# A change to a kernel

A Trainium2 kernel in Tile for eight cores. Each change is traced through the code before it is run; then its result is given, and at the end why.

## The inputs

From the reference program:

~~~python
D_MODEL = 1024
BATCH = 1
SEQ = 512
DEPTH = 2
CTX_LEN = 256
GRID_W = 64
EPS = 1e-6
D_CONV = 512
CONV_WIDTH = 31
GLA_HEADS = 4
GLA_DK = 64
GLA_DV = 128
GLA_QK = GLA_HEADS * GLA_DK
GLA_V = GLA_HEADS * GLA_DV
GLA_RANK = 16
GLA_GATE_NORM = 16.0
GLA_CHUNK = 64
ATT_HEADS = 8
ATT_KV_HEADS = 2
ATT_GROUP = ATT_HEADS // ATT_KV_HEADS
ATT_HD = 64
ATT_Q = ATT_HEADS * ATT_HD
ATT_KV = ATT_KV_HEADS * ATT_HD
ATT_BLOCK = 128
ROPE_AXIS_DIM = ATT_HD // 2
ROPE_THETA = 10000.0
IN_SPLITS = (D_CONV, D_CONV, D_CONV,
             GLA_QK, GLA_QK, GLA_V, GLA_V, GLA_RANK, GLA_RANK,
             ATT_Q, ATT_KV, ATT_KV, ATT_Q,
             D_MODEL, D_MODEL, D_MODEL)
N_IN = sum(IN_SPLITS)
kernel_name = 'hybrid_flow_block'
_drawn_inputs = setup_float32
def setup_float32(seed: int = 0) -> dict:
    key = jax.random.key(0)
    ks = jax.random.split(key, 22)
    def nrm(k, shape, s):
        return jax.random.normal(k, shape, jnp.float32) * s
    return {
        'x': nrm(ks[0], (BATCH, SEQ, D_MODEL), 1.0),
        'c': nrm(ks[1], (BATCH, D_MODEL), 1.0),
        'ctx': nrm(ks[2], (BATCH, CTX_LEN, D_MODEL), 1.0),
        'c_ctx': nrm(ks[3], (D_MODEL,), 1.0),
        'norm_g': 1.0 + nrm(ks[4], (DEPTH, D_MODEL), 0.02),
        'w_mod': nrm(ks[5], (DEPTH, D_MODEL, 3 * D_MODEL), 0.5 * D_MODEL ** -0.5),
        'b_mod': nrm(ks[6], (DEPTH, 3 * D_MODEL), 0.01),
        'w_in': nrm(ks[7], (DEPTH, D_MODEL, N_IN), D_MODEL ** -0.5),
        'b_in': nrm(ks[8], (DEPTH, N_IN), 0.01),
        'conv_dw_w': nrm(ks[9], (DEPTH, CONV_WIDTH, D_CONV), CONV_WIDTH ** -0.5),
        'conv_dw_b': nrm(ks[10], (DEPTH, D_CONV), 0.01),
        'conv_ln_g': 1.0 + nrm(ks[11], (DEPTH, D_CONV), 0.02),
        'conv_ln_b': nrm(ks[12], (DEPTH, D_CONV), 0.01),
        'w_conv_out': nrm(ks[13], (DEPTH, D_CONV, D_MODEL), D_CONV ** -0.5),
        'gla_w_gate': nrm(ks[14], (DEPTH, 2, GLA_RANK, GLA_QK), GLA_RANK ** -0.5),
        'gla_b_gate': nrm(ks[15], (DEPTH, 2, GLA_QK), 0.1),
        'gla_norm_g': 1.0 + nrm(ks[16], (DEPTH, GLA_DV), 0.02),
        'w_gla_out': nrm(ks[17], (DEPTH, GLA_V, D_MODEL), GLA_V ** -0.5),
        'q_norm_g': 1.0 + nrm(ks[18], (DEPTH, ATT_HD), 0.02),
        'k_norm_g': 1.0 + nrm(ks[19], (DEPTH, ATT_HD), 0.02),
        'w_attn_out': nrm(ks[20], (DEPTH, ATT_Q, D_MODEL), ATT_Q ** -0.5),
        'w_out': nrm(ks[21], (DEPTH, D_MODEL, D_MODEL), D_MODEL ** -0.5),
    }
def setup_float32(seed=0):
    import zlib
    import numpy as np
    out = dict(_drawn_inputs(seed))
    spreads = {}
    factors = {'ctx': 2.929,
     'c_ctx': 3.007,
     'norm_g': 8.0,
     'b_mod': 6.623,
     'b_in': 8.0,
     'conv_dw_b': 8.0,
     'conv_ln_g': 8.0,
     'conv_ln_b': 8.0,
     'gla_b_gate': 8.0,
     'gla_norm_g': 8.0,
     'q_norm_g': 8.0,
     'k_norm_g': 8.0}
    for name, (base, spread) in spreads.items():
        noise = np.random.default_rng([zlib.crc32(name.encode()), seed]).standard_normal(out[name].shape)
        drawn = base * np.exp(spread * noise) if base else spread * noise
        out[name] = jnp.asarray(drawn.astype(out[name].dtype))
    for name, factor in factors.items():
        out[name] = (out[name] * factor).astype(out[name].dtype)
    return out
def setup_inputs():
    return {k: jnp.asarray(v).astype(jnp.bfloat16) for k, v in setup_float32(0).items()}
~~~

## The kernel

This version passes the check below. Parts that the changes do not touch are left out, as marked.

~~~python
import ml_dtypes
import numpy as np
import concourse.bass as bass
from concourse import mybir
BF = mybir.dt.bfloat16
FH = mybir.dt.float16
F32 = mybir.dt.float32
ACT = mybir.ActivationFunctionType
OP = mybir.AluOpType
AX = mybir.AxisListType
P = 128
NC_ = 8
D = 1024
KT = 8
TX = 512
TC = 256
T = TX + TC
EPS = 1e-6
GROUPS = [list(range(8))]
C_QK, C_V, C_CONV, C_GATE, C_AG, C_Q, C_K, C_M = 0, 128, 256, 384, 512, 640, 768, 896
NCOL = 1280
R_B = 32
R_QKG, R_GNG, R_LNG, R_LNB, R_DWB = 52, 54, 56, 64, 72
A8 = ("core_a", "core_b", "hbm")
A4 = ("core_a", "core_b")
def input_shard_spec():
    return {
        "w_mod": (None, None, A8),
        "b_mod": (None, A8),
        "conv_dw_w": (None, None, A8),
        "conv_dw_b": (None, A8),
        "gla_w_gate": (None, None, None, A4),
        "gla_b_gate": (None, None, A4),
    }
def _tables():
# ... lines 36 to 38 left out
    same = (j // 64) == (i // 64)
# ... lines 40 to 46 left out
    for m in range(P):
        if m % 32 < 16:
            rot[m + 16, m] = -1.0
        else:
            rot[m - 16, m] = 1.0
    t = np.arange(TX)
    fr = 10000.0 ** (-np.arange(16, dtype=np.float32) / 16.0)
    ang = np.zeros((P, TX), np.float32)
    for p in range(P):
        d = p % 64
        pos = (t // 64) if d < 32 else (t % 64)
        ang[p] = pos.astype(np.float32) * fr[d % 16]
    f1 = np.concatenate([rot, eye], axis=1).astype(np.float32)
    f2 = np.concatenate([np.cos(ang), np.sin(ang)], axis=1).astype(np.float32)
    return b, f1, f2
LNX = "natural_log_exp_and_others"
EXT = "exp_and_others"
def kernel(tc, ins, outs):
# ... lines 65 to 77 left out
    with es:
        cst = es.enter_context(tc.sbuf_pool(name="cst", bufs=1))
        wk = es.enter_context(tc.sbuf_pool(name="wk", bufs=1))
        ps = es.enter_context(tc.psum_pool(name="ps", bufs=1))
        pinned = [True]
        class Pin:
            def __init__(self, e):
                self.e = e
            def __getattr__(self, name):
                f = getattr(self.e, name)
                def g(*a, **k):
                    r = f(*a, **k)
                    return tc.keep_in_program_order(r) if pinned[0] else r
                return g
        V, S, G, TE = Pin(nc.vector), Pin(nc.scalar), Pin(nc.gpsimd), Pin(nc.tensor)
        def preload(name):
            tc.keep_in_program_order(S.preload_act_table_set(name))
        def big(name, dt=F32):
            return ps.tile([P, 1024], dt, name=name, tag="big", bufs=3)
        def sml(name, dt=F32):
            return ps.tile([P, 512 if dt == F32 else 1024], dt, name=name, tag="sml", bufs=2)
        eyeh = cst.tile([P, P], FH, name="eyeh")
        rowt1 = wk.tile([32, P], BF, name="rowt1", tag="rowt1")
# ... lines 101 to 103 left out
        tb = cst.tile([P, bt.shape[1]], BF, name="tb")
        S.dma_start(out=tb[:], in_=bt_d[:, :])
        mF, mB, nmF, nmB, blk, eye = [tb[:, 128 * i:128 * i + 128] for i in range(6)]
        id2 = tb[:, 768:832]
        S.copy(out=eyeh[:], in_=eye)
        wmod = [None, None]
        def load_wmod(l, tag):
            wm = wk.tile([P, KT, 384], BF, name="wm", tag=tag)
            nc.sync.dma_start(out=wm[:], in_=ins["w_mod"][l].rearrange("(k p) n -> p k n", p=P))
            wmod[l] = wm
        load_wmod(0, "gay")
        bmod = wk.tile([1, 2, 384], BF, name="bmod")
        S.dma_start(out=bmod[:], in_=ins["b_mod"][:, :].unsqueeze(0))
        tf1 = cst.tile([P, ft1.shape[1]], F32, name="tf1")
        S.dma_start(out=tf1[:], in_=f1_d[:, :])
        rot, eyef = tf1[:, 0:128], tf1[:, 128:256]
        xn = wk.tile([P, 6, D], BF, name="xn", tag="h")
        for q_ in range(2):
            nc.sync.dma_start(out=xn[:, 2 * q_:2 * q_ + 2, :], in_=x_in[256 * q_:256 * q_ + 256, :].rearrange("(n p) d -> p n d", p=P))
        nc.sync.dma_start(out=xn[:, 4:6, :], in_=ctx_in.rearrange("(n p) d -> p n d", p=P))
        src_w = [w_in[l].rearrange("(k p) n -> p k n", p=P) for l in range(2)]
        hh_, kv_ = sp // 2, sp // 4
        SEG_A = ((C_QK, sp * 64 + 3104, 64), (C_QK + 64, kv_ * 64 + 3616, 64), (C_AG, sp * 64 + 3872, 64), (C_AG + 64, None, 32))
        SEG_B = ((C_V, sp * 64 + 2048, 64), (C_V + 64, kv_ * 64 + 3744, 64),
# ... lines 128 to 130 left out
        def load_seg(wt, l, segs):
            for dst, off, w in segs:
                src = src_w[l][:, :, 3072:3104] if off is None else src_w[l][:, :, bass.ds(off, w)]
                nc.sync.dma_start(out=wt[:, :, dst:dst + w], in_=src)
        def hold(ap, src):
            nc.gpsimd.tensor_copy(out=ap, in_=src)
        wt0 = cst.tile([P, KT, NCOL], BF, name="win0", tag="win")
        wins = [wt0]
        tf2 = cst.tile([P, ft2.shape[1]], F32, name="tf2")
        cosT, sinT = tf2[:, 0:512], tf2[:, 512:1024]
        rowa = wk.tile([16, P], BF, name="rowa")
        rowb = wk.tile([P, P], BF, name="rowb")
        G.memset(rowa[:], 0.0)
        G.memset(rowb[:], 0.0)
        wu = cst.tile([33, 2, P], BF, name="wu")
        G.memset(wu[:], 0.0)
        def brow(t_, r, c0, base, step, n, off, w=64):
            if n == 1:
                return G.dma_start(out=t_[r:r + 2, c0:c0 + w], in_=b_in[:, bass.ds(off + base, w)])
            return G.dma_start(out=t_[r:r + 2 * n, c0:c0 + w],
                        in_=b_in[:, base:base + step * n].rearrange("l (s c) -> s l c", s=n)[:, :, bass.ds(off, w)])
        def load_rows_a():
            h, kv = gp // 2, gp // 4
            brow(rowa, 0, 0, 3104, 0, 1, gp * 64)
            brow(rowa, 0, 64, 3616, 128, 2, kv * 64)
            brow(rowa, 4, 0, 3872, 0, 1, gp * 64)
            G.dma_start(out=rowa[4:6, 64:96], in_=b_in[:, 3072:3104])
            for d_ in range(2):
                G.dma_start(out=wu[16 * d_:16 * d_ + 16, :, 64 * d_:64 * d_ + 64], in_=ins["gla_w_gate"][:, d_].rearrange("l r c -> r l c"))
            G.dma_start(out=wu[32:33, :, :].rearrange("o l (d c) -> o l d c", d=2), in_=ins["gla_b_gate"][:, :, :].unsqueeze(0))
            brow(rowa, 2, 0, 2048, 0, 1, gp * 64)
        def load_rows_b():
            h = gp // 2
            (brow(rowb, R_B + 4, 0, 1536, 256, 2, h * 64))
            (G.dma_start(out=rowb[R_QKG:R_QKG + 2, 0:64], in_=ins["q_norm_g"][:, :]))
            (G.dma_start(out=rowb[R_QKG:R_QKG + 2, 64:128], in_=ins["k_norm_g"][:, :]))
            (G.dma_start(out=rowb[R_B + 8:R_B + 14, :],
                        in_=b_in[:, 4384:7456].rearrange("l (s c) -> s l c", s=3)[:, :, bass.ds(gp * 128, 128)]))
            (brow(rowb, R_B, 0, 0, 1024, 2, gp * 64))
            (brow(rowb, R_B, 64, 512, 2048, 2, gp * 64))
            (G.dma_start(out=rowb[0:31, :].rearrange("m (l c) -> m l c", l=2), in_=ins["conv_dw_w"][:, :, :].rearrange("l m c -> m l c")))
            (G.dma_start(out=rowb[R_DWB:R_DWB + 2, 0:64], in_=ins["conv_dw_b"][:, :]))
            (G.dma_start(out=rowb[R_GNG:R_GNG + 2, :], in_=ins["gla_norm_g"][:, :]))
            (G.dma_start(out=rowb[R_LNG:R_LNG + 8, :], in_=ins["conv_ln_g"].rearrange("l (k p) -> (l k) p", p=P)))
            (G.dma_start(out=rowb[R_LNB:R_LNB + 8, :], in_=ins["conv_ln_b"].rearrange("l (k p) -> (l k) p", p=P)))
        epsc = cst.tile([P, 4], F32, name="epsc")
# ... lines 177 to 181 left out
        hl = cst.tile([1, 4], BF, name="hl")
# ... lines 183 to 185 left out
        preload(LNX)
        t1 = sml("t1", BF)
        TE.transpose(t1[:, 0:32], rowt1[:, :], eye[0:32, 0:32])
        colA = cst.tile([P, 32], F32, name="colA")
        V.tensor_copy(out=colA[:], in_=t1[:, 0:32])
        cth = wk.tile([P, 16], F32, name="cth")
        V.tensor_scalar(out=cth[:], in0=colA[:, 0:16], scalar1=-80.0, scalar2=None, op0=OP.max)
        S.activation(cth[:], cth[:], ACT.Exp, scale=-1.0)
        V.tensor_scalar(out=cth[:], in0=cth[:], scalar1=1.0, scalar2=None, op0=OP.add)
        V.reciprocal(cth[:], cth[:])
        V.tensor_tensor(out=cth[:], in0=cth[:], in1=colA[:, 0:16], op=OP.mult)
        cs = cst.tile([P, KT, 4], FH, name="cs")
        V.tensor_copy(out=cs[:, :, 0:2], in_=cth[:].rearrange("p (j k) -> p k j", j=2))
        V.tensor_tensor(out=cs[:, :, 2:4], in0=cth[:].rearrange("p (j k) -> p k j", j=2), in1=cs[:, :, 0:2], op=OP.subtract)
        mevs = [None, None]
        def mod_k(l, pm, k):
            w = wmod[l][:, k, :] if l == 0 else wmod[l][k // 4][:, k % 4, :]
            TE.matmul(pm[0:4, 0:384], cs[:, k, :], w, start=(k == 0), stop=False)
            if k == KT - 1:
                TE.matmul(pm[0:4, 0:384], hl[:], bmod[:, l, :], start=False, stop=True)
        def mod_mine(l, pm):
            mine = wk.tile([4, 2, 384], FH, name="mmine", tag=f"mmine{l}")
            V.tensor_copy(out=mine[:, 0, :], in_=pm[0:4, 0:384])
            V.tensor_tensor(out=mine[:, 1, :], in0=pm[0:4, 0:384], in1=mine[:, 0, :], op=OP.subtract)
            return mine
        def mod_send(l, every, mine):
            with tc.collective(replica_groups=GROUPS, shared_outs=every, sems=2) as cc:
                incs = [cc.remote_dma_broadcast_einops(every[a_], mine[:, a_, :], remote_sem=cc.sems[a_], repeat="R p f -> S p R f") for a_ in range(2)]
                for a_ in range(2):
                    cc.wait_inc(cc.sems[a_], incs[a_], acquire=[every[a_]])
            mevs[l] = every
        def mod_cols(l, g0, g1, name):
            ev = mevs[l]
            pc = sml("pc")
            for g in range(g0, g1):
                for a_ in range(2):
                    TE.matmul(pc[:, 2 * g:2 * g + 2], ev[a_][:, g // 3, (g % 3) * P:(g % 3) * P + P], sel16[:], start=(a_ == 0), stop=(a_ == 1))
            m = cst.tile([P, g1 - g0, 2], F32, name=f"{name}{l}")
            V.tensor_copy(out=m[:].rearrange("p a b -> p (a b)"), in_=pc[:, 2 * g0:2 * g1])
            return m
        def mod_scale(l, m):
            A = cst.tile([P, KT, 2], F32, name=f"modA{l}")
            V.tensor_scalar(out=A[:], in0=m[:, 8:16, :], scalar1=1.0, scalar2=None, op0=OP.add)
            V.tensor_tensor(out=A[:], in0=A[:], in1=colA[:, 16 + 8 * l:24 + 8 * l].unsqueeze(2).to_broadcast([P, KT, 2]), op=OP.mult)
            return A
        def mod_recv(l):
            m = mod_cols(l, 0, 16, "mod")
            return m, mod_scale(l, m)
        def mod_gate_row():
            ev = mevs[1]
            gb = cst.tile([64, D], FH, name="gateb")
            pg = big("pg")
            for c0, c1, r, f in ((0, 256, 5, 128), (256, 512, 6, 0), (512, 640, 6, 256), (640, 1024, 7, 0)):
                for a_ in range(2):
                    TE.matmul(pg[0:64, c0:c1], selx[:], ev[a_][:, r, f:f + c1 - c0], start=(a_ == 0), stop=(a_ == 1))
            S.activation(gb[:], pg[0:64, :], ACT.Copy, scale=0.5)
            return gb
        sel16 = cst.tile([4, 2], FH, name="sel16")
        G.tensor_tensor(out=sel16[:], in0=eye[0:4, 0:2], in1=eye[0:4, 2:4], op=OP.add)
        selx = cst.tile([4, 64], FH, name="selx")
        G.tensor_copy(out=selx[:], in_=sel16[:, 0:1].to_broadcast([4, 64]))
        ss = wk.tile([P, 6], F32, name="ss")
        sqa = wk.tile([P, D], F32, name="sqa", tag="pe")
        sqv = wk.tile([P, D], F32, name="sqv", tag="pay")
        def sumsq(n):
            if n % 2:
                S.activation(sqa[:], xn[:, n, :], ACT.Square, accum_out=ss[:, n:n + 1])
            else:
                V.scalar_tensor_tensor(out=sqv[:], in0=xn[:, n, :], scalar=1.0, in1=xn[:, n, :], op0=OP.mult, op1=OP.mult, accum_out=ss[:, n:n + 1])
        sumsq(0)
        sumsq(1)
        pm0 = sml("pm")
        for k in range(KT):
            mod_k(0, pm0, k)
        mine0 = mod_mine(0, pm0)
        mod_send(0, [wk.tile([4, NC_, 384], FH, name=f"mevery{a_}", tag=f"he{a_}")[:] for a_ in range(2)], mine0)
# ... lines 262 to 266 left out
        for a_ in range(2):
            wm_ = wk.tile([P, 4, 384], BF, name="wm1", tag=("A1", "A2")[a_])
# ... lines 269 to 271 left out
        nc.sync.dma_start(out=tf2[:], in_=f2_d[:, :])
        load_seg(wt0, 0, SEG_B[6:])
        load_rows_b()
        for n in range(2, 6):
            sumsq(n)
        xT = wk.tile([P, KT, T], BF, name="xT", tag="xT")
        def xpose(src, idn, k, dt):
            tp = big("tp", dt) if k % 2 == 0 else sml("tp", dt)
            for n in range(6):
                TE.transpose(tp[:, n * P:(n + 1) * P], src[:, n, k * P:(k + 1) * P], idn)
            return tp
        def xT_k(k):
            tp = xpose(xn, eye, k, BF)
            (V.tensor_copy if k % 2 else S.copy)(out=xT[:, k, :], in_=tp[:, 0:T])
        xT_k(0)
        xT_k(1)
        lnr = wk.tile([P, 6], F32, name="lnr")
        S.activation(lnr[:], ss[:], ACT.Ln, bias=eps_c, scale=1.0 / D)
        rr = wk.tile([P, 6], F32, name="rr")
        S.activation(rr[:], lnr[:], ACT.Exp, scale=-0.5)
        xT_k(2)
        xr = wk.tile([P, 6, D], FH, name="xr", tag="xr")
        for n in range(6):
            V.tensor_scalar(out=xr[:, n, :], in0=xn[:, n, :], scalar1=rr[:, n:n + 1], scalar2=None, op0=OP.mult)
        xT_k(4)
        m_all = mod_cols(0, 0, 24, "mod")
        m0, g0 = m_all[:, 0:16, :], m_all[:, 16:24, :]
        A0 = mod_scale(0, m0)
        xT_k(3)
        xT_k(6)
        xT_k(5)
        xT_k(7)
        h = wk.tile([P, KT, T], FH, name="h", tag="h")
        whi = wk.tile([P, 2, KT, P], FH, name="whi", tag="pay")
        wlo = wk.tile([P, 2, KT, P], FH, name="wlo", tag="pe")
        wt = wins[0]
        pm1 = big("pm")
        for k in range(KT):
            tp = xpose(xr, eyeh[:], k, FH)
            mod_k(1, pm1, k)
            for (c0, c1, j) in ((0, TX, 0), (TX, T, 1)):
                if k % 2:
                    V.tensor_scalar(out=h[:, k, c0:c1], in0=tp[:, c0:c1], scalar1=A0[:, k, j:j + 1], scalar2=m0[:, k, j:j + 1], op0=OP.mult, op1=OP.add)
                else:
                    S.activation(h[:, k, c0:c1], tp[:, c0:c1], ACT.Identity, scale=A0[:, k, j:j + 1], bias=m0[:, k, j:j + 1])
        mine1 = mod_mine(1, pm1)
        rh = wk.tile([P, 2, 6], FH, name="rh")
        V.tensor_copy(out=rh[:, 0, :], in_=rr[:])
        V.tensor_tensor(out=rh[:, 1, :], in0=rr[:], in1=rh[:, 0, :], op=OP.subtract)
        t2 = sml("t2", BF)
        TE.transpose(t2[:, 0:16], rowa[:, :], eye[0:16, 0:16])
        cola = cst.tile([P, 16], F32, name="cola")
        V.tensor_copy(out=cola[:], in_=t2[:, 0:16])
        w32s = [wk.tile([P, KT, P], F32, name="w32", tag=("gay", "he0")[j]) for j in range(2)]
        for j in range(2):
            V.tensor_tensor(out=w32s[j][:], in0=wt[:, :, C_QK:C_QK + P], in1=A0[:, :, j:j + 1].to_broadcast([P, KT, P]), op=OP.mult)
            S.copy(out=whi[:, j], in_=w32s[j][:])
        shl = wk.tile([P, KT, 4], FH, name="shl")
        V.tensor_copy(out=shl[:, :, 0:2], in_=m0[:, 0:8, :])
        V.tensor_tensor(out=shl[:, :, 2:4], in0=m0[:, 0:8, :], in1=shl[:, :, 0:2], op=OP.subtract)
        ones16 = cst.tile([P, P], FH, name="ones16")
        onesb = cst.tile([P, P], BF, name="onesb")
        o512 = cst.tile([P, P], FH, name="o512")
        o512b = cst.tile([P, P], BF, name="o512b")
        o128b = cst.tile([P, P], BF, name="o128b")
        lrt = cst.tile([33, T], FH, name="lrt")
# ... lines 338 to 340 left out
        for a_ in range(2):
            dg = wk.tile([P, 6, P], FH, name="dg", tag=("A7", "A3")[a_])
            G.tensor_tensor(out=dg[:], in0=eyeh[:].unsqueeze(1).to_broadcast([P, 6, P]), in1=rh[:, a_, :].unsqueeze(2).to_broadcast([P, 6, P]), op=OP.mult)
            dgs.append(dg)
        vblk = cst.tile([P, 6, 2, 64], BF, name="vblk")
        G.memset(vblk[:], 0.0)
        av = cst.tile([P, 6, P], FH, name="av")
        G.memset(av[:, :, 64:128], 1.0)
        kA = cst.tile([65, T], FH, name="kA")
        G.memset(kA[64:65, :], 1.0)
        U = cst.tile([P, 544 + 288], FH, name="U")
        G.memset(U[:], 0.0)
        m65 = cst.tile([P, 6, 65], FH, name="m65")
        G.memset(m65[:], 0.0)
        sb = cst.tile([P, 12, 64], BF, name="sb")
        G.memset(sb[:], 0.0)
        taps = cst.tile([P, 2, 16], F32, name="taps")
# ... lines 358 to 360 left out
        col = cst.tile([P, P], F32, name="col")
        colh = cst.tile([P, P], F32, name="colh")
        dgws = [cst.tile([P, 16, 64], BF, name=f"dgw{l}") for l in range(2)]
        xres = [cst.tile([P, 4, 96], F32, name=f"xres{b}") for b in range(2)]
        def columns():
            t3 = sml("t3", BF)
            TE.transpose(t3[:, 0:P], rowb[:, :], eye)
            V.tensor_copy(out=col[:], in_=t3[:, 0:P])
            V.tensor_scalar(out=colh[:], in0=col[:], scalar1=0.5, scalar2=None, op0=OP.mult)
            V.tensor_copy(out=col[64:128, R_B + 4:R_B + 8], in_=col[0:64, R_B + 4:R_B + 8])
            for l in range(2):
                lo = 64 * l
                V.tensor_copy(out=taps[0:64, l, :], in_=col[lo:lo + 64, 0:31:2])
                V.tensor_copy(out=taps[64:128, l, 0:15], in_=col[lo:lo + 64, 1:30:2])
        def late_consts():
            for l in range(2):
                G.tensor_tensor(out=dgws[l][:], in0=id2.unsqueeze(1).to_broadcast([P, 16, 64]),
                                in1=taps[:, l, :].unsqueeze(2).to_broadcast([P, 16, 64]), op=OP.mult)
            for b in range(2):
                G.tensor_copy(out=xres[b][:, :, 0:64], in_=xT[:, 4 * b:4 * b + 4, bass.ds(gp * 64, 64)])
                G.tensor_copy(out=xres[b][:, :, 64:96], in_=xT[:, 4 * b:4 * b + 4, bass.ds(gp * 32 + TX, 32)])
        def load_wout(l, after=None):
            r = {}
            for nme in ("w_attn_out", "w_gla_out", "w_conv_out"):
                t_ = cst.tile([P, 4, D], BF, name=nme, tag=nme)
# ... lines 386 to 389 left out
            t_ = cst.tile([P, KT, D], BF, name="w_out", tag="w_out")
            if after is not None:
                hold(t_[0:4, 0, 0:1], after)
            nc.sync.dma_start(out=t_[:], in_=ins["w_out"][l].rearrange("(k p) n -> p k n", p=P))
            r["w_out"] = t_
            return r
        wouts = load_wout(0, A0[0:4, 0, 0:1])
        gateb_ = [None]
        xnat_ = []
        def layer(l, hsrc, xres, wo, gate2):
            last = l == 1
            wt = wins[l]
            nt = 64 if last else 96
            TQ = TX if last else T
            nq = TQ // P
            def hs(k, ctx):
                if l == 0:
                    return hsrc[:, k, TX:T] if ctx else hsrc[:, k, 0:TX]
                he_ = hsrc[k // 4]
                return he_[:, :, k % 4, 64:96] if ctx else he_[:, :, k % 4, 0:64]
            def bcol(g, lo=0, hi=P):
                return col[lo:hi, R_B + 2 * g + l:R_B + 2 * g + l + 1]
            def bcolh(g, lo=0, hi=P):
                return colh[lo:hi, R_B + 2 * g + l:R_B + 2 * g + l + 1]
            def acol(g, lo=0, hi=P):
                return cola[lo:hi, 2 * g + l:2 * g + l + 1]
            def proj(c0, n, full, name, alloc=big):
                pt = alloc(name)
                projk(pt, c0, n, full, range(KT))
                return pt
            def projk(pt, c0, n, full, ks):
                for k in ks:
                    w = wt[:, k, c0:c0 + n]
                    TE.matmul(pt[0:n, 0:TX], w, hs(k, 0), start=(k == 0), stop=(k == KT - 1))
                    if full:
                        TE.matmul(pt[0:n, TX:T], w, hs(k, 1), start=(k == 0), stop=(k == KT - 1))
            def v8(ap):
                return ap.rearrange("p (s t) -> p s t", s=NC_)
            def emit2(fn, j, dst):
                fn(dst[:, :, j, 0:64], 0, TX)
                if not last:
                    fn(dst[:, :, j, 64:96], TX, T)
            def exchange(d3, s3):
                with tc.collective(replica_groups=GROUPS, shared_outs=[d3], sems=1) as cc:
                    (recv,) = cc.sems
                    inc = cc.remote_dma_broadcast_einops(d3, s3, remote_sem=recv, rearrange="R p S f -> S p R f")
                    cc.wait_inc(recv, inc, acquire=[d3])
            PT_TAG = "xT"
# ... lines 438 to 449 left out
            qk = wk.tile([P, T], F32, name="qk", tag="A1")
            gqk = wk.tile([P, 1], F32, name="gqk")
            agx = wk.tile([64, T], FH, name="agx", tag="agx")
            vT = wk.tile([P, T], FH, name="vT", tag="aB")
            gv = wk.tile([P, 6, 64], FH, name="gv")
            def values():
                pv = proj(C_V, P, True, "pv")
                S.activation(vT[:], pv[:, 0:T], ACT.Identity, bias=acol(1))
            def values_t():
                pvt = sml("pvt", FH)
                for n in range(6):
                    TE.transpose(pvt[:, n * P:(n + 1) * P], vT[:, n * P:(n + 1) * P], eyeh[:])
                pvv = pvt[:, 0:T].rearrange("p (n c) -> p n c", c=P)
                V.tensor_copy(out=gv[:], in_=pvv[:, :, 0:64])
                V.tensor_copy(out=av[:, :, 0:64], in_=pvv[:, :, 64:128])
                G.tensor_copy(out=vblk[0:64, :, 0, :], in_=gv[0:64, :, :])
                G.tensor_copy(out=vblk[64:128, :, 1, :], in_=gv[64:128, :, :])
            l1 = wk.tile([P, 6, P], FH, name="l1", tag="A6")
            mn = wk.tile([P, 6, P], FH, name="mn", tag="A5")
            def zgate():
                pz = big("pz")
                for n in range(6):
                    TE.matmul(pz[:, n * P:(n + 1) * P], lrt[:, n * P:(n + 1) * P], wu[:, l, :], start=True, stop=True)
                la = wk.tile([P, T], F32, name="la", tag="A4")
                S.activation(la[:], pz[:, 0:T], ACT.Abs)
                S.activation(la[:], la[:], ACT.Exp, scale=-1.0)
                S.activation(l1[:].rearrange("p n c -> p (n c)"), la[:], ACT.Ln, bias=one_c)
                V.tensor_scalar(out=mn[:].rearrange("p n c -> p (n c)"), in0=pz[:, 0:T], scalar1=0.0, scalar2=None, op0=OP.min)
            V.tensor_scalar(out=agx[:, 0:TQ], in0=pa[0:64, 0:TQ], scalar1=acol(2, 0, 64), scalar2=0.5, op0=OP.add, op1=OP.mult)
            sq = wk.tile([P, T], FH, name="sq", tag="sq")
            if l == 0:
# ... lines 481 to 489 left out
                Rb = wk.tile([P, T], F32, name="Rb", tag="A8")
                S.copy(out=Rb[:], in_=prb[:, 0:T])
                bq0 = wk.tile([P, 2], F32, name="bq0")
                V.tensor_scalar(out=bq0[:], in0=pb[:, 0:2], scalar1=acol(0), scalar2=None, op0=OP.add)
                bq = wk.tile([P, 2], F32, name="bq")
# ... lines 495 to 519 left out
            rs = wk.tile([P, T], F32, name="rs", tag="A7")
# ... lines 521 to 529 left out
            qn = wk.tile([P, T], F32, name="qn", tag="A4")
            V.scalar_tensor_tensor(out=qn[:], in0=qk[:], scalar=gqk[:, 0:1], in1=rs[:], op0=OP.mult, op1=OP.mult)
            qc = wk.tile([P, TX], F32, name="qc", tag="A8")
            G.tensor_tensor(out=qc[:], in0=qn[:, 0:TX], in1=cosT, op=OP.mult)
            E2 = wk.tile([P, T], F32, name="E2", tag="A3")
            E1 = wk.tile([P, T], F32, name="E1", tag="A2")
            dec = wk.tile([P, 12], F32, name="dec")
# ... lines 537 to 540 left out
            decs = wk.tile([P, 12], F32, name="decs")
# ... lines 542 to 544 left out
            kin = wk.tile([P, T], BF, name="kin", tag="kin")
            V.scalar_tensor_tensor(out=kin[:], in0=pk[:, 0:T], scalar=bcol(3), in1=E2[:], op0=OP.add, op1=OP.mult)
            def half(name):
                return sml(name) if last else big(name)
            preload(EXT)
            pc = proj(C_CONV, P, not last, "pc", half)
            agt = wk.tile([64, T], FH, name="agt", tag="agt")
            sg = wk.tile([64, T], FH, name="sg", tag="A7")
# ... lines 553 to 566 left out
            qin = wk.tile([P, T], BF, name="qin", tag="qin")
            V.scalar_tensor_tensor(out=qin[:, 0:TQ], in0=pq[:, 0:TQ], scalar=bcol(2), in1=E1[:, 0:TQ], op0=OP.add, op1=OP.mult)
            rsn = wk.tile([P, TX], F32, name="rsn", tag="A6")
            V.tensor_tensor(out=rsn[:], in0=pr[:, 0:TX], in1=sinT, op=OP.mult)
            V.tensor_tensor(out=qn[:, 0:TX], in0=qc[:], in1=rsn[:], op=OP.add)
            qA = wk.tile([65, T], FH, name="qA", tag="qA")
            V.tensor_copy(out=qA[0:64, 0:TQ], in_=qn[0:64, 0:TQ])
            S.copy(out=kA[0:64, :], in_=qn[64:128, :])
            kT = wk.tile([P, 6, P], BF, name="kT", tag="kT")
            V.tensor_copy(out=kT[:].rearrange("p n c -> p (n c)"), in_=ptk[:, 0:T])
            pgt = proj(C_GATE, P, not last, "pgt", half)
            gth = wk.tile([P, T], FH, name="gth", tag="A7")
            S.activation(gth[:, 0:TQ], pgt[:, 0:TQ], ACT.Tanh, scale=0.5, bias=bcolh(1))
            if l == 0:
                q2 = wk.tile([P, T], FH, name="q2", tag="q2")
                k2 = wk.tile([P, T], FH, name="k2", tag="k2")
                kh = wk.tile([P, T], FH, name="kh", tag="aF")
# ... lines 584 to 588 left out
            gx = wk.tile([P, T], FH, name="gx", tag="A8")
# ... lines 590 to 597 left out
            y = wk.tile([P, 12, 64], F32, name="y", tag="A5")
            def chain(s):
                if s == 0:
                    V.tensor_copy(out=y[:, 1, :], in_=pcn[:, 0:64])
                else:
                    V.scalar_tensor_tensor(out=y[:, s + 1, :], in0=y[:, s, :], scalar=decs[:, s - 1:s], in1=pcn[:, s * 64:(s + 1) * 64], op0=OP.mult, op1=OP.add)
            gay = wk.tile([P, NC_, 5, nt], FH, name="gay", tag="gay")
            mx = wk.tile([P, 6], F32, name="mx")
            pns = {}
            def score_n(n):
                pn = big("pn")
                if n < 4:
                    TE.matmul(pn[:, 0:TX], qA[0:64, n * P:(n + 1) * P], kA[0:64, 0:TX], start=True, stop=True)
                TE.matmul(pn[:, TX:T], qA[0:64, n * P:(n + 1) * P], kA[0:64, TX:T], start=True, stop=True)
                pns[n] = pn
            def rowmax(n):
                V.tensor_reduce(out=mx[:, n:n + 1], in_=pns[n][:, (0 if n < 4 else TX):T], axis=AX.X, op=OP.max)
            def merge_gate(j):
                pm_ = proj(C_M + j * P, P, not last, "pm_", half)
                emit2(lambda o, a, b: S.activation(o, v8(pm_[:, a:b]), ACT.Tanh, scale=0.5, bias=bcolh(4 + j)), 1 + j, gay)
            score_n(0)
            for s in range(0, 3):
# ... lines 620 to 623 left out
            for s in range(3, 7):
                chain(s)
            emit2(lambda o, a, b: V.scalar_tensor_tensor(out=o, in0=v8(gth[:, a:b]), scalar=1.0, in1=v8(gx[:, a:b]), op0=OP.add, op1=OP.mult), 0, gay)
            for s in range(7, 11):
                chain(s)
# ... lines 629 to 636 left out
            merge_gate(2)
            if not last:
                score_n(4)
                score_n(5)
# ... lines 641 to 643 left out
            aF = wk.tile([P, 6, P], FH, name="aF", tag="aF")
            aB = wk.tile([P, 6, P], FH, name="aB", tag="aB")
            V.tensor_scalar(out=m65[:, 0:nq, 64:65], in0=mx[:, 0:nq].unsqueeze(2), scalar1=-1.0, scalar2=None, op0=OP.mult)
            for p0, mk, dst in ((0, mF, aF), (64, mB, aB)):
                pg = half("pg2")
                for n in range(nq):
                    TE.matmul(pg[:, n * P:(n + 1) * P], kin[p0:p0 + 64, n * P:(n + 1) * P], qin[p0:p0 + 64, n * P:(n + 1) * P], start=True, stop=True)
                V.tensor_tensor(out=dst[:, 0:nq, :], in0=pg[:, 0:TQ].rearrange("p (n c) -> p n c", c=P),
                                in1=mk.unsqueeze(1).to_broadcast([P, nq, P]), op=OP.mult)
            pmr = half("pmr")
            for n in range(nq):
                TE.matmul(pmr[0:65, n * P:(n + 1) * P], m65[:, n, :], eye, start=True, stop=True)
            V.tensor_copy(out=qA[64:65, 0:TQ], in_=pmr[64:65, 0:TQ])
            V.scalar_tensor_tensor(out=agx[:, 0:TQ], in0=agt[:, 0:TQ], scalar=1.0, in1=agx[:, 0:TQ], op0=OP.add, op1=OP.mult)
            preload(LNX)
            if l == 0:
                mev1 = wk.tile([4, 2, NC_, 384], FH, name="mev1", tag="h")
                mod_send(1, [mev1[:, a_] for a_ in range(2)], mine1)
            pcv = half("pcv")
            for off, c0, c1 in ((0, 0, TX), (544, TX, T)):
                if c0 >= TQ:
                    continue
                for mm in range(16):
                    TE.matmul(pcv[0:64, c0:c1], dgws[l][:, mm, :], U[:, off + 2 * mm:off + 2 * mm + c1 - c0], start=(mm == 0), stop=(mm == 15))
            emit2(lambda o, a, b: V.tensor_scalar(out=o[0:64], in0=v8(pcv[0:64, a:b]), scalar1=col[0:64, R_DWB + l:R_DWB + l + 1], scalar2=None, op0=OP.add), 4, gay)
            po = half("po")
            for n in range(nq):
                c = n * P
                TE.matmul(po[0:64, c:c + P], gv[:, n, :], aF[:, n, :], start=True, stop=False)
                TE.matmul(po[0:64, c:c + P], gv[:, n, :], aB[:, n, :], start=False, stop=False)
                for q_ in range(2):
                    TE.matmul(po[0:64, c + 64 * q_:c + 64 * q_ + 64], sb[:, 2 * n + q_, :], qin[:, c + 64 * q_:c + 64 * q_ + 64], start=False, stop=(q_ == 1))
            emit2(lambda o, a, b: S.activation(o[64:128], v8(po[0:64, a:b]), ACT.Copy, scale=1.0 / 16), 4, gay)
            ge = wk.tile([P, NC_, 5, nt], FH, name="ge", tag="xr")
            exchange(ge[:].rearrange("p r a t -> p r (a t)"), gay[:].rearrange("p s a t -> p s (a t)"))
            def pair(name, tags, dt=FH):
                return [wk.tile([P, 4, nt], dt, name=f"{name}{b}", tag=tags[b]) for b in range(2)]
            if not last:
                gatx = pair("gatx", ("A1", "A2"), F32)
                for b in range(2):
                    for c0, c1, j in ((0, 64, 0), (64, 96, 1)):
                        G.tensor_scalar(out=gatx[b][:, :, c0:c1], in0=gate2[:, 4 * b:4 * b + 4, j:j + 1].to_broadcast([P, 4, c1 - c0]), scalar1=0.5, scalar2=None, op0=OP.mult)
            PT = wk.tile([P, 6, T], FH, name="PT", tag="xT")
            pO = big("pO")
            kts = (4, 5, 0, 1, 2, 3)
            def pv_(i):
                kt = kts[i]
                if i < 2 and not last:
                    TE.matmul(pO[:, TX:T], av[:, kt, :], PT[:, kt, TX:T], start=(i == 0), stop=(i == 1))
                TE.matmul(pO[:, 0:TX], av[:, kt, :], PT[:, kt, 0:TX], start=(i == 0), stop=(i == 5))
            rc = wk.tile([64, T], F32, name="rc", tag="A5")
            rch = wk.tile([64, T], FH, name="rch", tag="A8")
            pay = wk.tile([64, NC_, nt], FH, name="pay", tag="pay")
            def recip(c0, c1):
                S.activation(rc[:, c0:c1], pO[64:128, c0:c1], ACT.Ln)
                S.activation(rch[:, c0:c1], rc[:, c0:c1], ACT.Exp, scale=-1.0)
            def payload(c0, c1, t0, t1):
                V.tensor_tensor(out=agx[:, c0:c1], in0=agx[:, c0:c1], in1=rch[:, c0:c1], op=OP.mult)
                V.tensor_tensor(out=pay[:, :, t0:t1], in0=v8(pO[0:64, c0:c1]), in1=v8(agx[:, c0:c1]), op=OP.mult)
            for i, kt in enumerate(kts):
                pS = big("pS") if (not last or kt % 2) else sml("pS1")
                nn = T if (kt >= 4 and not last) else TX
                for c0, c1 in ((0, TX), (TX, T)):
                    if c0 >= nn:
                        continue
                    TE.matmul(pS[:, c0:c1], kA[:, kt * P:(kt + 1) * P], qA[:, c0:c1], start=True, stop=(l == 1))
                    if l == 0:
                        TE.matmul(pS[:, c0:c1], k2[:, kt * P:(kt + 1) * P], q2[:, c0:c1], start=False, stop=True)
                S.activation(PT[:, kt, 0:nn], pS[:, 0:nn], ACT.Exp)
                if i >= 2:
                    pv_(i - 2)
                if i == 3 and not last:
                    recip(TX, T)
                    payload(TX, T, 64, 96)
# ... lines 718 to 720 left out
            oT = wk.tile([P, 4, nt], FH, name="oT", tag="aB")
            gG = wk.tile([P, 4, nt], FH, name="gG", tag="kT")
            gA = wk.tile([P, 4, nt], FH, name="gA", tag="kst")
            for r in range(2):
                V.tensor_copy(out=oT[64 * r:64 * r + 64], in_=ge[64:128, r::2, 4, :])
            osq = wk.tile([P, 4, nt], BF, name="osq", tag="kh")
            S.activation(osq[:], oT[:], ACT.Square)
            recip(0, TX)
            for r in range(2):
                V.tensor_scalar(out=gG[64 * r:64 * r + 64], in0=ge[64:128, r::2, 0, :], scalar1=col[64 * r:64 * r + 64, R_GNG + l:R_GNG + l + 1], scalar2=None, op0=OP.mult)
                V.tensor_copy(out=gA[64 * r:64 * r + 64], in_=ge[0:64, r::2, 0, :])
            pmu = sml("pmu")
            for R in range(8):
                TE.matmul(pmu[:, 0:nt], o512[0:64, :], ge[0:64, R, 4, :], start=(R == 0), stop=(R == 7))
            mu = wk.tile([P, nt], F32, name="mu", tag="mu")
            V.tensor_copy(out=mu[:], in_=pmu[:, 0:nt])
            prm = sml("prm")
            TE.matmul(prm[:, 0:nW], o128b[:], osq[:].rearrange("p k t -> p (k t)"), start=True, stop=True)
            orl = wk.tile([P, 4, nt], F32, name="orl", tag="A3")
            ors = wk.tile([P, 4, nt], FH, name="ors", tag="hm0")
            orlf, orsf = (t_[:].rearrange("p k t -> p (k t)") for t_ in (orl, ors))
            S.activation(orlf, prm[:, 0:nW], ACT.Ln, bias=eps_c, scale=256.0)
            S.activation(orsf, orlf, ACT.Exp, scale=-0.5, bias=ln16_c)
            if l == 0:
                m1, A1 = mod_recv(1)
                gateb_[0] = mod_gate_row()
            cd = wk.tile([P, 4, nt], F32, name="cd", tag="kin")
            for r in range(2):
                (V, G)[r].tensor_tensor(out=cd[64 * r:64 * r + 64], in0=ge[0:64, r::2, 4, :], in1=mu[0:64].unsqueeze(1).to_broadcast([64, 4, nt]), op=OP.subtract)
            csq = wk.tile([P, 4, nt], BF, name="csq", tag="sq")
            S.activation(csq[:], cd[:], ACT.Square)
            pvr = sml("pvr")
            for k in range(4):
                TE.matmul(pvr[:, 0:nt], o512b[:], csq[:, k, :], start=(k == 0), stop=(k == 3))
            crs = wk.tile([P, nt], F32, name="crs", tag="crs")
            S.activation(crs[:], pvr[:, 0:nt], ACT.Ln, bias=eps_c)
            S.activation(crs[:], crs[:], ACT.Exp, scale=-0.5)
            payload(0, TX, 0, 64)
            pe = wk.tile([64, NC_, nt], FH, name="pe", tag="pe")
            exchange(pe[:], pay[:])
            V.tensor_tensor(out=ors[:], in0=oT[:], in1=ors[:], op=OP.mult)
            gT = wk.tile([P, 4, nt], FH, name="gT", tag="aF")
            V.tensor_tensor(out=gT[:], in0=ors[:], in1=gG[:], op=OP.mult)
            cn = wk.tile([P, 4, nt], FH, name="cn", tag="agt")
            V.tensor_tensor(out=cn[:], in0=cd[:], in1=crs[:].unsqueeze(1).to_broadcast([P, 4, nt]), op=OP.mult)
            aT = wk.tile([P, 4, nt], FH, name="aT", tag="qA")
            for r in range(2):
                V.tensor_copy(out=aT[64 * r:64 * r + 64], in_=pe[:, r::2, :])
            for k in range(4):
                lg, lb = (col[:, r_ + 4 * l + k:r_ + 4 * l + k + 1] for r_ in (R_LNG, R_LNB))
                if k < 3:
                    V.tensor_scalar(out=cn[:, k, :], in0=cn[:, k, :], scalar1=lg, scalar2=lb, op0=OP.mult, op1=OP.add)
                else:
                    S.activation(cn[:, k, :], cn[:, k, :], ACT.Identity, scale=lg, bias=lb)
            if l == 0:
                wt1 = cst.tile([P, KT, NCOL], BF, name="win1", tag="win")
# ... lines 777 to 780 left out
            cth_ = wk.tile([P, 4, nt], F32, name="cth_", tag="qin")
            ct16 = wk.tile([P, 4, nt], FH, name="ct16", tag="hm1")
            V.tensor_scalar(out=ct16[:], in0=cn[:], scalar1=-43.0, scalar2=None, op0=OP.max)
            S.activation(cth_[:], ct16[:], ACT.Exp, scale=-1.0)
            S.activation(cth_[:], cth_[:], ACT.Ln, bias=one_c)
            S.activation(ct16[:], cth_[:], ACT.Exp, scale=-1.0)
            def branch(src, wn, name):
                r_ = []
                for b in range(2):
                    py = big(name)[:, 0:4 * nt].rearrange("p (q t) -> p q t", q=4)
                    for q_ in range(4):
                        for k in range(4):
                            TE.matmul(py[:, q_, :], wo[wn][:, k, (4 * b + q_) * P:(4 * b + q_ + 1) * P], src[:, k, :], start=(k == 0), stop=(k == 3))
                    r_.append(py)
                return r_
            def geh(slot, b):
                return ge[:, 4 * b:4 * b + 4, slot, :]
            def merge(dst, slot, src):
                for b in range(2):
                    V.scalar_tensor_tensor(out=dst[b][:], in0=geh(slot, b), scalar=1.0, in1=src[b], op0=OP.add, op1=OP.mult)
            accg = pair("accg", ("A4", "A6"))
            merge(accg, 2, branch(gT, "w_gla_out", "pyg"))
            V.tensor_tensor(out=cn[:], in0=cn[:], in1=gA[:], op=OP.mult)
            cT = wk.tile([P, 4, nt], FH, name="cT", tag="agx2")
# ... lines 805 to 815 left out
            if last:
                fins = [wk.tile([64, 512], BF, name=f"fin{hh}", tag=f"fin{hh}") for hh in range(2)]
                alls = [cst.tile([64, NC_, 512], BF, name=f"alls{hh}", tag=("win", "w_conv_out")[hh]) for hh in range(2)]
                with tc.collective(replica_groups=GROUPS, shared_outs=[a_[:] for a_ in alls], sems=2) as cc:
                    incs = []
                    for hh in range(2):
                        pf = sml("pf")
                        for k in range(8):
                            TE.matmul(pf[0:64, :], mT[k // 4][:, k % 4, :], wo["w_out"][:, k, hh * 512:hh * 512 + 512], start=(k == 0), stop=(k == 7))
                        tf_ = wk.tile([64, 512], F32, name="tf_", tag=("A2", "A3")[hh])
                        V.tensor_tensor(out=tf_[:], in0=pf[0:64, :], in1=gateb_[0][:, hh * 512:hh * 512 + 512], op=OP.mult)
                        V.tensor_tensor(out=fins[hh][:], in0=tf_[:], in1=xnat_[0][:, hh * 512:hh * 512 + 512], op=OP.add)
                        incs.append(cc.remote_dma_broadcast_einops(alls[hh][:], fins[hh][:], remote_sem=cc.sems[hh], repeat="R p f -> S p R f"))
                    for hh in range(2):
                        cc.wait_inc(cc.sems[hh], incs[hh], acquire=[alls[hh][:]])
                for hh in range(2):
                    nc.sync.dma_start(out=out[0].rearrange("(r p) d -> p r d", p=64)[:, :, hh * 512:hh * 512 + 512], in_=alls[hh][:])
                return None
            hx = wk.tile([P, 16 * nt + D], F32, name="hx", tag="h")
            aem = hx[:, 0:16 * nt].rearrange("p (a k t) -> p a k t", a=4, k=4)
            xnat = hx[0:64, 16 * nt:]
            AE = [aem[:, b] for b in range(2)]
            ME = [aem[:, 2 + b] for b in range(2)]
            for b in range(2):
                for src_, dst_ in ((A1, AE), (m1, ME)):
                    for c0, c1, j in ((0, 64, 0), (64, 96, 1)):
                        G.tensor_copy(out=dst_[b][:, :, c0:c1], in_=src_[:, 4 * b:4 * b + 4, j:j + 1].to_broadcast([P, 4, c1 - c0]))
            x2 = xres
            x2q = pair("x2q", ("sq", "kh"), BF)
            xa = pair("xa", ("A5", "A3"), F32)
            pst = sml("pst")
            for b in range(2):
                px = big("px")[:, 0:4 * nt].rearrange("p (q t) -> p q t", q=4)
                for k4 in range(2) if b == 0 else (None,):
                    for q_ in range(4):
                        for k in range(8) if k4 is None else range(4 * k4, 4 * k4 + 4):
                            TE.matmul(px[:, q_, :], wo["w_out"][:, k, (4 * b + q_) * P:(4 * b + q_ + 1) * P], mT[k // 4][:, k % 4, :], start=(k == 0 and (q_ == 0 or k4 is None)), stop=(k == 7 and (q_ == 3 or k4 is None)))
                V.tensor_tensor(out=gatx[b][:], in0=px, in1=gatx[b][:], op=OP.mult)
# ... lines 854 to 859 left out
            r2 = wk.tile([P, nt], F32, name="r2")
# ... lines 861 to 872 left out
            he = [wk.tile([P, NC_, 4, nt], FH, name=f"he{b}", tag=f"he{b}") for b in range(2)]
# ... lines 874 to 887 left out
~~~

## The check

Each version is built for the chip and then run in the instruction-level simulator with its race detector on. The run must end, and the outputs must be finite and agree with the reference within bounds. A version can fail by a data race, a semaphore race, a deadlock, NaN or inf, wrong values, a read of memory that it has not written, or a refusal by the build. The simulator fills memory that was never written with NaN and refuses most reads of bytes that still belong to an earlier tile. Tile gives a tile its slot at its first write; tiles of one tag take their slots in the order in which the code first writes them, while other ready work may be reordered; a deadlock over slots is found when the kernel is built.

## Change 1, to the kernel above

~~~diff
--- before.py
+++ after.py
@@ -117,7 +117,7 @@
         tf1 = cst.tile([P, ft1.shape[1]], F32, name="tf1")
         S.dma_start(out=tf1[:], in_=f1_d[:, :])
         rot, eyef = tf1[:, 0:128], tf1[:, 128:256]
-        xn = wk.tile([P, 6, D], BF, name="xn", tag="h")
+        xn = cst.tile([P, 6, D], BF, name="xn", tag="w_out")
         for q_ in range(2):
             nc.sync.dma_start(out=xn[:, 2 * q_:2 * q_ + 2, :], in_=x_in[256 * q_:256 * q_ + 256, :].rearrange("(n p) d -> p n d", p=P))
         nc.sync.dma_start(out=xn[:, 4:6, :], in_=ctx_in.rearrange("(n p) d -> p n d", p=P))
@@ -214,13 +214,15 @@
                 for a_ in range(2):
                     cc.wait_inc(cc.sems[a_], incs[a_], acquire=[every[a_]])
             mevs[l] = every
-        def mod_cols(l, g0, g1, name):
+        def mod_cols_mm(l, g0, g1):
             ev = mevs[l]
             pc = sml("pc")
             for g in range(g0, g1):
                 for a_ in range(2):
                     TE.matmul(pc[:, 2 * g:2 * g + 2], ev[a_][:, g // 3, (g % 3) * P:(g % 3) * P + P], sel16[:], start=(a_ == 0), stop=(a_ == 1))
-            m = cst.tile([P, g1 - g0, 2], F32, name=f"{name}{l}")
+            return pc
+        def mod_cols_ev(l, g0, g1, pc):
+            m = cst.tile([P, g1 - g0, 2], F32, name=f"mod{l}")
             V.tensor_copy(out=m[:].rearrange("p a b -> p (a b)"), in_=pc[:, 2 * g0:2 * g1])
             return m
         def mod_scale(l, m):
@@ -228,16 +230,15 @@
             V.tensor_scalar(out=A[:], in0=m[:, 8:16, :], scalar1=1.0, scalar2=None, op0=OP.add)
             V.tensor_tensor(out=A[:], in0=A[:], in1=colA[:, 16 + 8 * l:24 + 8 * l].unsqueeze(2).to_broadcast([P, KT, 2]), op=OP.mult)
             return A
-        def mod_recv(l):
-            m = mod_cols(l, 0, 16, "mod")
-            return m, mod_scale(l, m)
-        def mod_gate_row():
+        def mod_gate_mm():
             ev = mevs[1]
-            gb = cst.tile([64, D], FH, name="gateb")
             pg = big("pg")
             for c0, c1, r, f in ((0, 256, 5, 128), (256, 512, 6, 0), (512, 640, 6, 256), (640, 1024, 7, 0)):
                 for a_ in range(2):
                     TE.matmul(pg[0:64, c0:c1], selx[:], ev[a_][:, r, f:f + c1 - c0], start=(a_ == 0), stop=(a_ == 1))
+            return pg
+        def mod_gate_ev(pg):
+            gb = cst.tile([64, D], FH, name="gateb")
             S.activation(gb[:], pg[0:64, :], ACT.Copy, scale=0.5)
             return gb
         sel16 = cst.tile([4, 2], FH, name="sel16")
@@ -252,8 +253,8 @@
                 S.activation(sqa[:], xn[:, n, :], ACT.Square, accum_out=ss[:, n:n + 1])
             else:
                 V.scalar_tensor_tensor(out=sqv[:], in0=xn[:, n, :], scalar=1.0, in1=xn[:, n, :], op0=OP.mult, op1=OP.mult, accum_out=ss[:, n:n + 1])
-        sumsq(0)
-        sumsq(1)
+        for n in range(6):
+            sumsq(n)
         pm0 = sml("pm")
         for k in range(KT):
             mod_k(0, pm0, k)
@@ -272,48 +273,44 @@
         nc.sync.dma_start(out=tf2[:], in_=f2_d[:, :])
         load_seg(wt0, 0, SEG_B[6:])
         load_rows_b()
-        for n in range(2, 6):
-            sumsq(n)
         xT = wk.tile([P, KT, T], BF, name="xT", tag="xT")
         def xpose(src, idn, k, dt):
             tp = big("tp", dt) if k % 2 == 0 else sml("tp", dt)
             for n in range(6):
                 TE.transpose(tp[:, n * P:(n + 1) * P], src[:, n, k * P:(k + 1) * P], idn)
             return tp
-        def xT_k(k):
+        def xT_k(k, on_dve):
             tp = xpose(xn, eye, k, BF)
-            (V.tensor_copy if k % 2 else S.copy)(out=xT[:, k, :], in_=tp[:, 0:T])
-        xT_k(0)
-        xT_k(1)
+            (V.tensor_copy if on_dve else S.copy)(out=xT[:, k, :], in_=tp[:, 0:T])
         lnr = wk.tile([P, 6], F32, name="lnr")
         S.activation(lnr[:], ss[:], ACT.Ln, bias=eps_c, scale=1.0 / D)
         rr = wk.tile([P, 6], F32, name="rr")
         S.activation(rr[:], lnr[:], ACT.Exp, scale=-0.5)
-        xT_k(2)
         xr = wk.tile([P, 6, D], FH, name="xr", tag="xr")
         for n in range(6):
             V.tensor_scalar(out=xr[:, n, :], in0=xn[:, n, :], scalar1=rr[:, n:n + 1], scalar2=None, op0=OP.mult)
-        xT_k(4)
-        m_all = mod_cols(0, 0, 24, "mod")
+        for k in (0, 2, 4, 6):
+            xT_k(k, False)
+        pm1 = sml("pm")
+        for k in range(KT):
+            mod_k(1, pm1, k)
+        pc0 = mod_cols_mm(0, 0, 24)
+        m_all = mod_cols_ev(0, 0, 24, pc0)
         m0, g0 = m_all[:, 0:16, :], m_all[:, 16:24, :]
         A0 = mod_scale(0, m0)
-        xT_k(3)
-        xT_k(6)
-        xT_k(5)
-        xT_k(7)
         h = wk.tile([P, KT, T], FH, name="h", tag="h")
         whi = wk.tile([P, 2, KT, P], FH, name="whi", tag="pay")
         wlo = wk.tile([P, 2, KT, P], FH, name="wlo", tag="pe")
         wt = wins[0]
-        pm1 = big("pm")
         for k in range(KT):
             tp = xpose(xr, eyeh[:], k, FH)
-            mod_k(1, pm1, k)
             for (c0, c1, j) in ((0, TX, 0), (TX, T, 1)):
                 if k % 2:
                     V.tensor_scalar(out=h[:, k, c0:c1], in0=tp[:, c0:c1], scalar1=A0[:, k, j:j + 1], scalar2=m0[:, k, j:j + 1], op0=OP.mult, op1=OP.add)
                 else:
                     S.activation(h[:, k, c0:c1], tp[:, c0:c1], ACT.Identity, scale=A0[:, k, j:j + 1], bias=m0[:, k, j:j + 1])
+        for k in (1, 3, 5, 7):
+            xT_k(k, True)
         mine1 = mod_mine(1, pm1)
         rh = wk.tile([P, 2, 6], FH, name="rh")
         V.tensor_copy(out=rh[:, 0, :], in_=rr[:])
@@ -685,21 +682,23 @@
                         G.tensor_scalar(out=gatx[b][:, :, c0:c1], in0=gate2[:, 4 * b:4 * b + 4, j:j + 1].to_broadcast([P, 4, c1 - c0]), scalar1=0.5, scalar2=None, op0=OP.mult)
             PT = wk.tile([P, 6, T], FH, name="PT", tag="xT")
             pO = big("pO")
+            pOc = None if last else sml("pOc")
             kts = (4, 5, 0, 1, 2, 3)
             def pv_(i):
                 kt = kts[i]
                 if i < 2 and not last:
-                    TE.matmul(pO[:, TX:T], av[:, kt, :], PT[:, kt, TX:T], start=(i == 0), stop=(i == 1))
+                    TE.matmul(pOc[:, 0:TC], av[:, kt, :], PT[:, kt, TX:T], start=(i == 0), stop=(i == 1))
                 TE.matmul(pO[:, 0:TX], av[:, kt, :], PT[:, kt, 0:TX], start=(i == 0), stop=(i == 5))
             rc = wk.tile([64, T], F32, name="rc", tag="A5")
             rch = wk.tile([64, T], FH, name="rch", tag="A8")
             pay = wk.tile([64, NC_, nt], FH, name="pay", tag="pay")
             def recip(c0, c1):
-                S.activation(rc[:, c0:c1], pO[64:128, c0:c1], ACT.Ln)
+                src = pOc[64:128, 0:TC] if c0 else pO[64:128, 0:TX]
+                S.activation(rc[:, c0:c1], src, ACT.Ln)
                 S.activation(rch[:, c0:c1], rc[:, c0:c1], ACT.Exp, scale=-1.0)
             def payload(c0, c1, t0, t1):
                 V.tensor_tensor(out=agx[:, c0:c1], in0=agx[:, c0:c1], in1=rch[:, c0:c1], op=OP.mult)
-                V.tensor_tensor(out=pay[:, :, t0:t1], in0=v8(pO[0:64, c0:c1]), in1=v8(agx[:, c0:c1]), op=OP.mult)
+                V.tensor_tensor(out=pay[:, :, t0:t1], in0=v8(pOc[0:64, 0:TC] if c0 else pO[0:64, 0:TX]), in1=v8(agx[:, c0:c1]), op=OP.mult)
             for i, kt in enumerate(kts):
                 pS = big("pS") if (not last or kt % 2) else sml("pS1")
                 nn = T if (kt >= 4 and not last) else TX
@@ -742,8 +741,8 @@
             S.activation(orlf, prm[:, 0:nW], ACT.Ln, bias=eps_c, scale=256.0)
             S.activation(orsf, orlf, ACT.Exp, scale=-0.5, bias=ln16_c)
             if l == 0:
-                m1, A1 = mod_recv(1)
-                gateb_[0] = mod_gate_row()
+                pc1 = mod_cols_mm(1, 0, 16)
+                pg1 = mod_gate_mm()
             cd = wk.tile([P, 4, nt], F32, name="cd", tag="kin")
             for r in range(2):
                 (V, G)[r].tensor_tensor(out=cd[64 * r:64 * r + 64], in0=ge[0:64, r::2, 4, :], in1=mu[0:64].unsqueeze(1).to_broadcast([64, 4, nt]), op=OP.subtract)
@@ -755,12 +754,17 @@
             crs = wk.tile([P, nt], F32, name="crs", tag="crs")
             S.activation(crs[:], pvr[:, 0:nt], ACT.Ln, bias=eps_c)
             S.activation(crs[:], crs[:], ACT.Exp, scale=-0.5)
+            if l == 0:
+                gateb_[0] = mod_gate_ev(pg1)
             payload(0, TX, 0, 64)
             pe = wk.tile([64, NC_, nt], FH, name="pe", tag="pe")
             exchange(pe[:], pay[:])
             V.tensor_tensor(out=ors[:], in0=oT[:], in1=ors[:], op=OP.mult)
             gT = wk.tile([P, 4, nt], FH, name="gT", tag="aF")
             V.tensor_tensor(out=gT[:], in0=ors[:], in1=gG[:], op=OP.mult)
+            if l == 0:
+                m1 = mod_cols_ev(1, 0, 16, pc1)
+                A1 = mod_scale(1, m1)
             cn = wk.tile([P, 4, nt], FH, name="cn", tag="agt")
             V.tensor_tensor(out=cn[:], in0=cd[:], in1=crs[:].unsqueeze(1).to_broadcast([P, 4, nt]), op=OP.mult)
             aT = wk.tile([P, 4, nt], FH, name="aT", tag="qA")
~~~

### Trace

1. Hunks, in order.
 - `xn` moves from `wk` tag "h" to `cst` tag "w_out"; shape is unchanged.
 - `mod_cols` and `mod_gate_row` split into matmul and evacuation halves (PSUM tags "sml", "big"); `mod_recv` goes.
 - `sumsq(2..5)` moves ahead of `pm0`.
 - `xT_k` is reordered: even k on ScalarE before the h loop, odd k on VectorE after it.
 - `pm1` moves from "big" to "sml", and its 32+4 KiB-column work is issued before `pc0`.
 - Attention context columns move from `pO[:, TX:T]` to a new "sml" tile `pOc`; `recip` and `payload` select between them.
 - In layer 0, the `pc1`/`pg1` matmuls stay in place, with evacuations later.

2. Correction to step 1: `pm1` is simply [4, 384] fp32, 1536 bytes of one 2 KiB bank, accumulated over 8 k values plus the bias matmul.

3. `xn` under "w_out". It has 6·1024·2 = 12288 bytes per partition; the tag's weight tile has 8·1024·2 = 16384, so the slot does not grow. Tag "h" still holds `h` at 8·768·2 = 12288 and `hx` at (1536+1024)·4 = 10240. Can the weight overwrite `xn` while it is being read? The first write of the weight is `hold(t_[0:4, 0, 0:1], after)` in `load_wout(0, A0[0:4, 0, 0:1])`, coded after the last reader, the transposes of `xT_k(7, True)`. Tile makes that write wait for the release, and the DMA into `t_[:]` overlaps the held element. Could this wait close a cycle through GpSimd? The transposes need `xn`, `eye`, a PSUM slot and VectorE evacuations, none of which needs a GpSimd instruction coded after the hold. No cycle closes. The left-out lines of `load_wout` concern the other three weights.

4. `h` no longer shares a slot with `xn`. This is what lets odd `xT_k` read `xn` after the h loop wrote `h`. The order on tag "h" becomes `h`, `mev1`, `hx`. `mev1` is still acquired through `shared_outs` in `mod_send(1, ...)`, after the projections that read `h`.

5. `sumsq`. Six columns of `ss` are written: 0, 2, 4 by VectorE, 1, 3, 5 by ScalarE, all before `S.activation(lnr[:], ss[:], ACT.Ln, ...)`. `xn`'s three loads are already issued on the sync queue. `sqa`/`sqv` (tags "pe", "pay") precede `wlo`/`whi` in code as before. `mine0` is delayed.

6. Startup "sml" slots, two of one bank each. First writes run `t1`, `pm0`, `pm1`, `pc0`, `tp`(k=1), `tp`(k=3), and so on. `t1` is freed by `colA`, `pm0` by `mine0`. `pm1` stays live until `mine1`, after the loop. Does `tp`(k=1) have to wait for `pm1`'s slot, a deadlock since `mine1` sits behind the loop on VectorE? That needs strict rotation over slots. In the starting kernel `pm1` was a "big" tile held across the loop while `tp` for k=0, 2, 4, 6 passed through three slots; under rotation `tp`(4) would have met `pm1`, and that version passes. Slots therefore come from whichever is free, and `tp`(1) takes `pc0`'s slot, freed by `V.tensor_copy(out=m[:]...)`, which precedes the loop.

7. Running on one "sml" slot. `tp`(1) is evacuated by two `V.tensor_scalar`, then `tp`(3), 5, 7; after the loop `xT_k(1, True)` to `xT_k(7, True)` pass the same way, one VectorE copy each, followed by `mine1`. Every evacuation comes before the next allocation in VectorE order. Even k use "big", three slots with nothing pinned now; ScalarE evacuates xT 0, 2, 4, 6 and then h. `t2` follows `mine1`. No cycle.

8. `mod_k(1, pm1, k)` now precedes `pc0` on TensorE. It reads `cs`, `hl`, `bmod` and `wmod[1]`, whose tiles are made in the `wm1` loop above it. That loop's loading lines are partly left out, but it precedes the definitions of `A0` and `m0`, so it cannot wait on them. `pm1`'s group starts at k=0 and stops on the bias, alone in its bank; the Trainium skill's PSUM page says a `first_mm` clears bits over the whole bank, but `pc0` has another tile. Inside `pc0` each pair of columns finishes its two matmuls before the next start.

9. `pOc`. Layer 0, i=2: `pv_(0)` writes `pOc[:, 0:TC]` with start from kt=4; i=3: `pv_(1)` ends it with kt=5. Only then does the `i == 3` branch call `recip(TX, T)` and `payload(TX, T, 64, 96)`. `PT[:, kt, TX:T]` was written because nn = T for kt 4 and 5. Source widths: 256 columns against `rc[:, 512:768]`; `v8` gives [64, 8, 32] against `pay[:, :, 64:96]`. For c0 = 0 both use `pO[..., 0:TX]`. In layer 1, `pOc` is None, but the context calls are gated by `not last` and c0 = 0 never evaluates it. Starts remain at partitions 0 and 64; engines and dtypes are unchanged. `pO` and `pOc` lie in different banks, so neither start clears the other's bits.

10. Is "sml" enough there? In layer 0 `pS` uses "big" throughout, and `half` is "big". `pOc` is released by the payload at i=3, before `pmu`. Then `pmu` (freed by `mu`), `prm` (freed by the `orlf` Ln), `pc1`, `pvr`. `pc1` is held until after `gT`; `pvr` needs the other slot, freed by evacuations coded earlier. No "sml" tile is printed between `pvr` and `mod_cols_ev(1, 0, 16, pc1)`.

11. "big" there: `pO` and `pg1` are live together; no further "big" is requested before `branch(gT, ...)`. `mod_gate_ev(pg1)` runs on ScalarE after `crs`, whose input `pvr` needs neither. `payload(0, TX, 0, 64)` frees `pO`.

12. Late evacuation order. `mod_cols_ev` and `mod_scale` on VectorE precede `aT`, the first printed reader of `pe`, so they do not depend on the exchange. `m1` and `A1` are next read in the GpSimd copies into `hx`, later in code. `hx` reuses `mev1`'s slot only after the `pc1` and `pg1` matmuls, its readers. `gateb_[0]` is read only in layer 1. Copy runs between LNX functions, and the ScalarE page says copy is in every set.

13. Weighing: no fault follows from the printed lines. The riskiest new access is the odd-k "sml" tile beside the held `pm1`; the free-slot evidence in step 6, with `pc0` evacuated before the loop, closes it. Next is the late read of `xn`, closed by the hold's slot wait. The forecast is that the version passes.

Verdict before the run: it passes the check (chance of passing: 91 in 100).

### Result

The version passed the check.

## Why change 1 passed

A near version deadlocked:

~~~text
concourse.bass_interp.DeadlockException: Deadlock detected!
Tile h_341 (needed by I-351, InstActivation from kernel.py::89) is waiting for a slot of tag 'h' (without tag= or offset=, a tile's tag is its name) of pool 'wk' (bufs=1); all of that tag's slots are held by xn_121.
Tile tp_371 (needed by I-372, InstMatmult from kernel.py::89) is waiting for a slot of tag 'sml' of pool 'ps' (bufs=2); all of that tag's slots are held by pm_277, tp_353.
If the tiles on a line above must be live at the same time, raise bufs= for their tag or give some of them another tag.
[cut]
~~~

From that version to this one:

~~~diff
--- before.py
+++ after.py
@@ -118,5 +118,5 @@
         S.dma_start(out=tf1[:], in_=f1_d[:, :])
         rot, eyef = tf1[:, 0:128], tf1[:, 128:256]
-        xn = wk.tile([P, 6, D], BF, name="xn", tag="h")
+        xn = cst.tile([P, 6, D], BF, name="xn", tag="w_out")
         for q_ in range(2):
             nc.sync.dma_start(out=xn[:, 2 * q_:2 * q_ + 2, :], in_=x_in[256 * q_:256 * q_ + 256, :].rearrange("(n p) d -> p n d", p=P))
~~~

The easiest place to break is the late read of `xn`. The loop `for k in (1, 3, 5, 7): xT_k(k, True)` transposes `xn` after the loop that writes `h`. The line that keeps this right is `xn = cst.tile([P, 6, D], BF, name="xn", tag="w_out")`.

With `xn` in tag "h" of `wk` (bufs=1), the first write of `h` needs a slot that is free only after those late transposes. The near version's message says this: `h_341`, needed by I-351, waits for tag 'h', held by `xn_121`. I-351 is likely the even-k `S.activation(h[:, k, c0:c1], ...)`.

The late transposes sit behind the `h` loop in program order, and its odd-k tiles cannot be evacuated without `h`. So `tp_371` finds `pm_277` and `tp_353` in both 'sml' slots; these are likely `pm1` and an odd-k tile of the `h` loop. The cycle closes. The 'sml' line follows from it: this version keeps the same 'sml' tiles and passes.

Under "w_out", the next owner's first write, `hold(t_[0:4, 0, 0:1], after)`, is coded after every reader of `xn`. Of the deciding rule, a slot taken at first write and, here, freed after the last reader, the first half comes from the check's text; the message shows the slot of tag 'h' still held by `xn_121`. In the starting kernel `xn` shared 'h' safely because every `xT_k` preceded the `h` loop.

On a chip. No chip run of this version is shown, and a pass in the simulator leaves that open.

The trace in hindsight. Step 4 decided it: `h` no longer shares a slot with `xn`, which "lets odd `xT_k` read `xn` after the h loop wrote `h`"; step 3 closed the new slot.

Step 1 is false: "32+4 KiB-column work". `pm1` uses 384 columns, 1536 bytes per partition, as step 2 corrects.

Step 6 is false: "under rotation `tp`(4) would have met `pm1`". First writes in tag "big" there ran `tp`(0), `pm1`, `tp`(2), `tp`(4), `tp`(6); with three slots `tp`(6) would meet it. Its conclusion survives.

The pass settles for the builder the doubts over 'sml' and "big" slots in steps 7, 10 and 11. Steps 3 and 8 leaned on code partly left out, in `load_wout` and the `wm1` loop.

To carry over. When reads of a tile are moved past the first write of another tile in its single-slot tag, check that the two no longer share that tag, and that the next owner of the new tag is first written after the last moved read.
